# A change to a kernel

A Trainium2 kernel in Tile for eight cores. Each change is traced through the code before it is run; then its result is given, and at the end why.

## The inputs

From the reference program:

~~~python
D_MODEL = 1024
BATCH = 1
SEQ = 2048
DEPTH = 1
EPS = 1e-6
N_HEADS_ATT = 8
N_KV_HEADS = 2
HEAD_DIM_ATT = 64
GROUP_SIZE = N_HEADS_ATT // N_KV_HEADS
WINDOW = 128
BLOCK = 128
N_HEADS_M = 4
HEAD_DIM_M = 128
CHUNK = 128
CONV_WIDTH = 3
ATT_Q = N_HEADS_ATT * HEAD_DIM_ATT
ATT_KV = N_KV_HEADS * HEAD_DIM_ATT
M_W = N_HEADS_M * HEAD_DIM_M
MIX_WIDTH = ATT_Q + M_W
N_GATES = 4 * N_HEADS_M
IN_SIZES = [ATT_Q, ATT_KV, ATT_KV, M_W, M_W, M_W, M_W, N_GATES]
IN_COLS = int(sum(IN_SIZES))
IN_SPLITS = [int(s) for s in np.cumsum(IN_SIZES)[:-1]]
D_FF = ((8 * D_MODEL // 3 + 255) // 256) * 256
N_MOD = 6
kernel_name = "hymba_style_attn_mlstm_encoder_layer"
_drawn_inputs = setup_float32
def setup_float32(seed: int = 0) -> dict:
    key = jax.random.key(0)
    ks = jax.random.split(key, 20)
    nrm = lambda k, shape, scale: jax.random.normal(k, shape, jnp.float32) * scale
    gain = lambda k, shape: 1.0 + 0.02 * jax.random.normal(k, shape, jnp.float32)
    fb = jnp.linspace(3.0, 6.0, N_HEADS_M, dtype=jnp.float32)
    b_gates = jnp.concatenate([
        nrm(ks[8], (DEPTH, N_HEADS_M), 0.1),
        fb + nrm(ks[9], (DEPTH, N_HEADS_M), 0.1),
        nrm(ks[10], (DEPTH, N_HEADS_M), 0.1),
        fb + nrm(ks[11], (DEPTH, N_HEADS_M), 0.1),
    ], axis=-1)
    return {
        "x": nrm(ks[0], (BATCH, SEQ, D_MODEL), 1.0),
        "c": nrm(ks[1], (BATCH, D_MODEL), 1.0),
        "w_mod": nrm(ks[2], (DEPTH, D_MODEL, N_MOD * D_MODEL), D_MODEL ** -0.5),
        "b_mod": nrm(ks[3], (DEPTH, N_MOD * D_MODEL), 0.02),
        "g_norm1": gain(ks[4], (DEPTH, D_MODEL)),
        "w_in": nrm(ks[5], (DEPTH, D_MODEL, IN_COLS), D_MODEL ** -0.5),
        "conv_w": nrm(ks[6], (DEPTH, CONV_WIDTH, 2 * M_W), CONV_WIDTH ** -0.5),
        "conv_b": nrm(ks[7], (DEPTH, 2 * M_W), 0.02),
        "b_gates": b_gates,
        "sink": nrm(ks[12], (DEPTH, N_HEADS_ATT), 0.5),
        "g_attn_out": gain(ks[13], (DEPTH, ATT_Q)),
        "g_mlstm_out": gain(ks[14], (DEPTH, M_W)),
        "w_out": nrm(ks[15], (DEPTH, MIX_WIDTH, D_MODEL), MIX_WIDTH ** -0.5),
        "g_norm2": gain(ks[16], (DEPTH, D_MODEL)),
        "w_ffn_in": nrm(ks[17], (DEPTH, D_MODEL, 2 * D_FF), D_MODEL ** -0.5),
        "w_ffn_out": nrm(ks[18], (DEPTH, D_FF, D_MODEL), D_FF ** -0.5),
        "g_final": gain(ks[19], (D_MODEL,)),
    }
def setup_float32(seed=0):
    import zlib
    import numpy as np
    out = dict(_drawn_inputs(seed))
    spreads = {}
    factors = {'g_norm1': 6.535,
     'conv_b': 200.0,
     'sink': 8.0,
     'g_attn_out': 63.798,
     'g_mlstm_out': 100.645,
     'g_norm2': 13.715,
     'g_final': 22.283}
    for name, (base, spread) in spreads.items():
        noise = np.random.default_rng([zlib.crc32(name.encode()), seed]).standard_normal(out[name].shape)
        drawn = base * np.exp(spread * noise) if base else spread * noise
        out[name] = __import__('jax').numpy.asarray(drawn.astype(out[name].dtype))
    for name, factor in factors.items():
        out[name] = (out[name] * factor).astype(out[name].dtype)
    return out
def setup_inputs():
    return {k: jnp.asarray(v).astype(jnp.bfloat16) for k, v in setup_float32(0).items()}
~~~

## The kernel

This version passes the check below. Parts that the changes do not touch are left out, as marked.

~~~python
import ml_dtypes
import numpy as np
import concourse.bass as bass
from concourse import mybir
from concourse.libnrt import ArmIdentity, get_dma_mask_from_physical
BF = mybir.dt.bfloat16
HF = mybir.dt.float16
F32 = mybir.dt.float32
ALU = mybir.AluOpType
AF = mybir.ActivationFunctionType
G8 = [list(range(8))]
D, T, HALO, FF = 1024, 256, 128, 2816
EPS = 1e-6
# ... lines 14 to 17 left out
def _core_tables():
    tab = np.zeros((8, 8, 116), np.float32)
    i = np.arange(8)
    for r in range(8):
# ... lines 22 to 31 left out
        for rr in range(8):
            tab[r, :, 90 + rr] = (i < rr) if own_dir == 0 else (i > rr)
            for j in range(8):
                ok = j < rr if own_dir == 0 else j > rr
                tab[r, rr, 107 + j] = 0.0 if ok else NEG
# ... lines 37 to 42 left out
def kernel(tc, ins, outs):
    nc = tc.nc
    V, S, P, PE, SP = nc.vector, nc.scalar, nc.gpsimd, nc.tensor, nc.sync
# ... lines 46 to 76 left out
    with contextlib.ExitStack() as es:
        ET = mybir.EngineType
        es.enter_context(tc.manual_schedule(engines={ET.PE, ET.Activation, ET.DVE, ET.SP, ET.Pool}))
        cp = es.enter_context(tc.sbuf_pool(name="const", bufs=1))
        wp = es.enter_context(tc.sbuf_pool(name="wts", bufs=1))
        ap = es.enter_context(tc.sbuf_pool(name="act", bufs=1))
        ps = es.enter_context(tc.psum_pool(name="ps", bufs=1))
        def mm(shape=(128, 512), dt=F32, tag="mm", bufs=4, name="mmt"):
            return ps.tile(list(shape), dt, tag=tag, bufs=bufs, name=name)
        def tr(shape, dt, name):
            return mm(shape, dt, tag="tr", bufs=2, name=name)
        def ac(shape, name, dt=F32):
            return mm(shape, dt, tag="ac", bufs=2, name=name)
# ... lines 90 to 94 left out
        S.dma_start(out=cv8[:], in_=ins["c"][0].rearrange("(k p) -> k p", p=128))
# ... lines 96 to 107 left out
        P.affine_select(out=ident[:], in_=ident[:], pattern=[[-1, 128]], compare_op=ALU.is_equal, fill=0.0, base=0, channel_multiplier=1)
        vec = cp.tile([128, 128], BF, name="vec")
        P.memset(vec[:], 0.0)
        onesb = cp.tile([128, 128], BF, name="onesb")
        P.memset(onesb[:], 1.0)
        idh = cp.tile([128, 128], HF, name="idh")
        P.tensor_copy(idh[:], ident[:])
        mhalf = cp.tile([128, 8], F32, name="mhalf")
        P.memset(mhalf[:], -0.5)
        idf = cp.tile([128, 128], F32, name="idf")
        P.tensor_copy(idf[:], ident[:])
        CG2, CCW, CCB, CGA = 16, 24, 48, 56
# ... lines 120 to 127 left out
        P.memset(epst[:], EPS)
# ... lines 129 to 132 left out
        fb = cp.tile([36, 256], F32, name="fb", tag="g1", bufs=3)
# ... lines 134 to 146 left out
        def table(i, f):
            S.activation(tdum[:, i:i + 1], tsrc[:], f)
        def rstd(dst, ss, n):
            P.tensor_scalar(dst, ss, 1.0 / n, EPS, ALU.mult, ALU.add)
            P.tensor_tensor(out=dst, in0=dst, in1=mhalf[:, 0:dst.shape[1]], op=ALU.pow)
        def rstd_act(dst, ss, n):
            S.activation(dst, ss, AF.Sqrt, bias=epst[:], scale=1.0 / n)
            V.reciprocal(dst, dst)
# ... lines 155 to 157 left out
        table(0, AF.Tanh)
        c_ps = tr((128, 8), BF, "cps")
        PE.transpose(c_ps[:], cv8[:], ident[0:8, 0:8])
        S.activation(th[:], c_ps[:], AF.Tanh, scale=0.5)
        table(1, AF.Sqrt)
        V.scalar_tensor_tensor(sc0[:], th[:], 1.0, c_ps[:], ALU.add, ALU.mult)
        V.tensor_scalar(cT[:], sc0[:], 0.5, None, ALU.mult)
        mp1 = ac((128, 2), "mp1")
# ... lines 166 to 177 left out
        def load_win(key, c0, n):
# ... lines 179 to 181 left out
            SP.dma_start(out=sl, in_=w_in[0].rearrange("(k p) c -> p k c", p=128)[:, :, c0:c0 + n])
# ... lines 183 to 190 left out
        SP.dma_start(out=fl[:], in_=ftab[bass.ds(pid, 1), :].broadcast_to([128, 8]))
# ... lines 192 to 201 left out
        xtc = [mm((128, 4, 256), HF, name="xtc%d" % i) for i in range(2)]
        xth = [mm((128, 4, 256), HF, name="xth%d" % i) for i in range(2)]
        def sumsq(t):
            junk = ap.tile([128, 1024], BF, name="junk", tag="lg", bufs=3)
            if t == 2:
                V.tensor_tensor_reduce(out=junk[:], in0=xs[:, t, :], in1=xs[:, t, :], scale=1.0, scalar=0.0, op0=ALU.mult, op1=ALU.add, accum_out=ss1[:, t:t + 1])
            else:
                S.activation(junk[:], xs[:, t, :], AF.Square, accum_out=ss1[:, t:t + 1])
            S.activation(rs1[:, t:t + 1], ss1[:, t:t + 1], AF.Sqrt, bias=epst[:], scale=1.0 / D)
# ... lines 211 to 229 left out
        V.tensor_tensor(out=mc1[:], in0=mall1[:].rearrange("p r i -> p (r i)"), in1=vta[:, CBM:CBM + 16], op=ALU.add)
        A1 = cp.tile([128, 8], F32, name="A1")
        V.scalar_tensor_tensor(A1[:], mc1[:, 8:16], 1.0, vta[:, CG1:CG1 + 8], ALU.add, ALU.mult)
# ... lines 233 to 235 left out
        def xevac(src, dst, k, act):
            if act:
                S.activation(dst, src[k // 4][:, k % 4, :], AF.Identity, bias=B1[:, k:k + 1], scale=A1[:, k:k + 1])
            else:
                V.tensor_scalar(dst, src[k // 4][:, k % 4, :], A1[:, k:k + 1], B1[:, k:k + 1], ALU.mult, ALU.add)
# ... lines 241 to 244 left out
        vt = cp.tile([128, 64], F32, name="vt")
# ... lines 246 to 250 left out
        P.dma_start(out=sink[:], in_=ins["sink"][0:1, :].broadcast_to([128, 8]))
# ... lines 252 to 257 left out
        wout = []
        for g0 in range(2):
            wt = wp.tile([128, 4, 1024], BF, name="wout%d" % g0, tag="wr", bufs=5)
            SP.dma_start(out=wt[:], in_=ins["w_out"][0, g0 * 512:(g0 + 1) * 512, :].rearrange("(k p) c -> p k c", p=128))
            wout.append(wt)
        SP.dma_start(out=gfin[:], in_=ins["g_final"][:].unsqueeze(0).broadcast_to([128, 1024]))
# ... lines 264 to 268 left out
        P.tensor_scalar(dse[:, 0, 0:128], dse[:, 0, 0:128], fl[:, 2:3], None, ALU.add)
        P.tensor_scalar(dse[:, 1, 256:384], dse[:, 1, 256:384], fl[:, 3:4], None, ALU.add)
# ... lines 271 to 279 left out
        gps = ac((100, 256), "gps")
# ... lines 281 to 286 left out
        table(0, AF.Exp)
        V.tensor_scalar(fb[0:4, :], gps[0:4, :], bG[0:4], None, ALU.add)
        V.tensor_scalar(fb[32:36, :], gps[32:36, ::-1], bG[32:36], None, ALU.add)
        fa = cp.tile([36, 256], F32, name="fa", tag="g1", bufs=3)
        S.activation(fa[:], fb[:], AF.Abs)
        S.activation(fa[:], fa[:], AF.Exp, scale=-1.0)
# ... lines 293 to 297 left out
        table(2, AF.Tanh)
# ... lines 299 to 301 left out
        def q_part(m):
            qps = mm((128, 256), name="qps")
# ... lines 304 to 307 left out
        V.tensor_copy(vt[:], vt_ps[:, 0:64])
        lf = cp.tile([36, 256], F32, name="lf", tag="g1", bufs=3)
        V.scalar_tensor_tensor(lf[:], fb[:], 0.0, fa[:], ALU.min, ALU.subtract)
        bc = cp.tile([36, 256], F32, name="bc")
        V.tensor_tensor_scan(bc[:], lf[:], zer[:].broadcast_to([36, 256]), 0.0, ALU.add, ALU.add)
        kps = mm(name="kps")
        vps = mm((128, 4, 128), name="vps")
        def k_mm(c0, src):
            n = src.shape[2]
            for k in range(8):
                PE.matmul(kps[:, c0:c0 + n], wq[:, k, 0:128], src[:, k, :], start=k == 0, stop=k == 7)
# ... lines 319 to 329 left out
        S.copy(kpad[0:64, 0, :], kps[0:64, :])
        S.copy(kpad[64:128, 1, :], kps[0:64, :])
        S.copy(va[:], vps[:])
        def k_second():
            S.activation(kpad[0:64, 2, :], kps[64:128, :], AF.Copy, scale=4.0)
            S.activation(kpad[64:128, 3, :], kps[64:128, :], AF.Copy, scale=4.0)
        for c, e, f in ((0, 127, 0), (257, 128, 1)):
            V.tensor_scalar(xc[:, :, c:c + 1], xh[:, :, e:e + 1], fl[:, f:f + 1], None, ALU.mult)
        cz = cp.tile([36, 256], F32, name="cz")
        ba = cp.tile([36, 2], F32, name="ba")
        nzm = cp.tile([36, 1], F32, name="nzm")
        zn = cp.tile([36, 3, 256], F32, name="zn")
        def gate_scan():
            V.tensor_scalar(z[0:4, :], gps[64:68, :], bG[64:68], None, ALU.add)
            V.tensor_scalar(z[32:36, :], gps[96:100, ::-1], bG[96:100], None, ALU.add)
            V.tensor_tensor(out=z[:], in0=z[:], in1=bc[:], op=ALU.subtract)
            V.tensor_tensor_scan(cz[:], z[:], z[:], NEG, ALU.max, ALU.max)
            V.tensor_copy(ba[:, 0:1], bc[:, 255:256])
            V.tensor_tensor(out=ba[:, 1:2], in0=bc[:, 255:256], in1=cz[:, 255:256], op=ALU.add)
            V.tensor_scalar(nzm[:], cz[:, 255:256], -1.0, None, ALU.mult)
# ... lines 350 to 357 stand in the diff
        ptile = {}
        def conv_a(key, half, h):
            u = ap.tile([128, 258], BF, name="u_" + key, tag="u", bufs=3)
            ups = mm((128, 258), name="ups")
            for k in range(8):
                PE.matmul(ups[:], wsl[key][:, k, h * 128:(h + 1) * 128], xc[:, k, :], start=k == 0, stop=k == 7)
            S.copy(u[:], ups[:])
            c0 = ap.tile([128, 256], BF, name="c0", tag="c0", bufs=4)
            c1 = ap.tile([128, 256], BF, name="c1", tag="c1", bufs=4)
            i = half * 4 + h
            P.tensor_scalar(c0[:], u[:, 0:256], vt[:, CCW + i:CCW + i + 1], vt[:, CCB + i:CCB + i + 1], ALU.mult, ALU.add)
            P.tensor_scalar(c1[:], u[:, 2:258], vt[:, CCW + 16 + i:CCW + 17 + i], 0.0, ALU.mult, ALU.add)
            ptile[key, h] = (u, c0, c1)
        def conv_b(key, half, h):
            u, c0, c1 = ptile[key, h]
            i = half * 4 + h
            V.scalar_tensor_tensor(c0[:], u[:, 1:257], vt[:, CCW + 8 + i:CCW + 9 + i], c0[:], ALU.mult, ALU.add)
            V.tensor_tensor(out=c0[:], in0=c0[:], in1=c1[:], op=ALU.add)
            S.activation(c1[:], c0[:], AF.Tanh, scale=0.5)
        def conv_c(key, dst, h):
            u, c0, c1 = ptile[key, h]
            V.scalar_tensor_tensor(dst[:, h, :], c1[:], 1.0, c0[:], ALU.add, ALU.mult)
        def v_part(t):
            vp = mm(name="vmps")
            for k in range(8):
                PE.matmul(vp[:], xc[:, k, 1 + t * 128:129 + t * 128], wsl["vm"][:, k, :], start=k == 0, stop=k == 7)
            S.copy(vag[:, t, :, 0:128], vp[:].rearrange("p (h d) -> p h d", h=4))
        def o_part(t, hf):
            op_ = mm((128, 256), name="omps")
            cs = slice(hf * 256, (hf + 1) * 256)
            for k in range(8):
                PE.matmul(op_[:], xc[:, k, 1 + t * 128:129 + t * 128], wsl["om"][:, k, cs], start=k == 0, stop=k == 7)
            S.activation(og[:, t, cs], op_[:], AF.Tanh, scale=0.5)
# ... lines 391 to 397 stand in the diff
            sps = mm((128, 384), name="sps")
            PE.matmul(sps[:], qT[:, h // 2, t * 128:(t + 1) * 128], kpad[:, (h // 4) * 2 + h % 2, t * 128:t * 128 + 384], start=True, stop=True)
            lg = ap.tile([128, 384], F32, name="lg", tag="lg", bufs=3)
            V.tensor_tensor_reduce(out=lg[:], in0=sps[:], in1=dse[:, t, :], scale=2.0 ** -(h + 1), scalar=nsink[:, h:h + 1], op0=ALU.add, op1=ALU.min, accum_out=nmx[:, t, h:h + 1])
            return lg
        def softmax_exp(t, h, lg):
            pb = ap.tile([128, 384], HF, name="pb", tag="pb", bufs=3)
            S.activation(pb[:], lg[:], AF.Exp, bias=nmx[:, t, h:h + 1], scale=-1.0, accum_out=den[:, t, h:h + 1])
            return pb
        def pt_part(pb, act):
            tp = tr((128, 3, 128), HF, "ptp")
            for b in range(3):
                PE.transpose(tp[:, b, :], pb[:, b * 128:(b + 1) * 128], idh[:])
            pT = ap.tile([128, 3, 128], HF, name="pT", tag="pT", bufs=2)
            if act:
                S.copy(pT[:], tp[:])
            else:
                V.tensor_copy(pT[:], tp[:])
# ... lines 416 to 429 left out
                for f in fill.get(g, ()):
                    f()
                if i >= 0:
                    pv_part(i // 8, i % 8, pT, aps[i // 8])
        def att_sink(t):
            V.tensor_tensor(out=skd[:, t, :], in0=sink[:], in1=nmx[:, t, :], op=ALU.add)
            S.activation(skd[:, t, :], skd[:, t, :], AF.Exp)
        def att_end(t, aps):
            V.tensor_tensor(out=den[:, t, :], in0=den[:, t, :], in1=skd[:, t, :], op=ALU.add)
            V.reciprocal(den[:, t, :], den[:, t, :])
            att = ap.tile([128, 512], HF, name="att", tag="hn", bufs=1)
            V.tensor_tensor(out=att[:].rearrange("p (h e) -> p h e", h=8), in0=aps[:].rearrange("p (h e) -> p h e", h=8), in1=den[:, t, :].unsqueeze(2).broadcast_to([128, 8, 64]), op=ALU.mult)
            junk = ap.tile([128, 512], BF, name="junk2", tag="lg", bufs=3)
            S.activation(junk[:], att[:], AF.Square, accum_out=ssa[:, t:t + 1])
            rstd(rsa[:, t:t + 1], ssa[:, t:t + 1], 512)
# ... lines 445 to 455 stand in the diff
            for q in range(2):
                PE.matmul(ba_ps[:, q * 36:(q + 1) * 36], ba[:, q:q + 1], idf[0:36, 0:36], start=True, stop=True)
            barow = cp.tile([1, 72], F32, name="barow")
            V.tensor_copy(barow[:], ba_ps[:])
            with tc.collective(replica_groups=G8, shared_outs=[bae[:]], sems=1) as cc:
                inc = cc.remote_dma_broadcast_einops(bae[:], barow[:], remote_sem=cc.sems[0], repeat="R p f -> S (R p) f")
                cc.wait_inc(cc.sems[0], inc, acquire=[bae[:]])
        zt = cp.tile([128, 3, 2, 36], F32, name="zt")
        vw = ap.tile([128, 2, 2, 4, 129], BF, name="vw", tag="t4k")
        ktm = ap.tile([128, 2, 4, 128], BF, name="ktm", tag="ktm")
        kvs = ap.tile([128, 8, 129], BF, name="kvs", tag="kvs")
        kvr = ap.tile([128, 8, 129], BF, name="kvr")
        def z_cols():
            zp = tr((128, 2, 2, 36), F32, "ztps")
            for q in range(2):
                for t in range(2):
                    PE.transpose(zp[:, q, t, :], zn[:, q, t * 128:(t + 1) * 128], idf[0:36, 0:36])
            V.tensor_copy(zt[:, 0:2], zp[:])
        def v_weight(t, ds):
            for d in ds:
                V.tensor_tensor(out=vw[:, t, d], in0=vag[:, t], in1=zt[:, 1, t, d * 32:d * 32 + 4].unsqueeze(2).broadcast_to([128, 4, 129]), op=ALU.mult)
        def k_tok(t):
            tp = tr((128, 4, 128), BF, "ktp")
            for h in range(4):
                PE.transpose(tp[:, h, :], kf[:, h, t * 128:(t + 1) * 128], ident[:])
            if t:
                V.tensor_scalar(ktm[:, t], tp[:], 0.5, None, ALU.mult)
            else:
                S.activation(ktm[:, t], tp[:], AF.Copy, scale=0.5)
        def chunk_states():
            for g0, n in ((0, 3), (3, 3), (6, 2)):
                kvp = mm((128, 3, 129), name="kvp")
# ... lines 488 to 492 left out
                S.copy(kvs[:, g0:g0 + n, :], kvp[:, 0:n, :])
# ... lines 494 to 507 left out
        def coef1():
# ... lines 509 to 516 left out
            for q in range(2):
                V.tensor_tensor_reduce(out=oj[:], in0=bae[:, q * 36:(q + 1) * 36], in1=ct[:, 54:90], scale=1.0, scalar=0.0, op0=ALU.mult, op1=ALU.add, accum_out=own[:, q:q + 1])
            V.tensor_scalar(rb[:, 0:9], ct[:, 98:107], own[:, 0:1], None, ALU.mult)
            V.tensor_scalar(rb[:, 9:17], idf[0:8, 0:8], own[:, 1:2], None, ALU.mult)
        def coef2():
# ... lines 522 to 524 left out
            V.tensor_tensor(out=Wl[:], in0=W_ps[:], in1=ct[:, 107:116], op=ALU.add)
# ... lines 526 to 528 left out
        def coef3():
            Wt_ps = tr((128, 8), F32, "Wtps")
            PE.matmul(Wt_ps[:], e8t, Wc[:], start=True, stop=True)
            V.tensor_tensor(out=kr[:].rearrange("p (a b) -> p a b", a=8), in0=Wt_ps[:].unsqueeze(2).broadcast_to([128, 8, 16]), in1=d16t.rearrange("p (a b) -> p a b", a=8), op=ALU.mult)
# ... lines 533 to 536 left out
        def prefix_states():
            for g0, n in ((0, 3), (3, 3), (6, 2)):
                pp = mm((128, 3, 129), name="pp")
                PE.matmul(pp[:, 0:n, :], krT[:], kvr[:, g0:g0 + n, :], start=True, stop=True)
                S.copy(pst[:, g0:g0 + n, :], pp[:, 0:n, :])
# ... lines 542 to 547 left out
        def maxima1():
# ... lines 549 to 551 left out
            mb = cp.tile([36, 256], F32, name="mb", tag="g1", bufs=3)
            mbn = cp.tile([36, 256], F32, name="mbn", tag="g1", bufs=3)
            P.tensor_tensor(out=mb[:], in0=M[:], in1=bc[:], op=ALU.add)
# ... lines 555 to 557 left out
        def maxima2(mbn):
            V.tensor_scalar(nmhl[0:36, :], Mn[:], -1.0, None, ALU.mult)
            V.scalar_tensor_tensor(nmhl[64:100, :], Mn[:], -1.0, nmhl[0:36, :], ALU.mult, ALU.subtract)
            S.activation(zn[:, 2, :], mbn[:], AF.Exp, scale=-1.0)
            S.activation(be[:], Mn[:], AF.Exp, bias=mprev[:], scale=-1.0)
        def maxima3():
            zp = tr((128, 2, 36), F32, "ztp2")
            for t in range(2):
                PE.transpose(zp[:, t, :], zn[:, 2, t * 128:(t + 1) * 128], idf[0:36, 0:36])
            V.tensor_copy(zt[:, 2], zp[:])
        mc2 = cp.tile([128, 32], F32, name="mc2")
# ... lines 569 to 572 left out
        def mod2a(i0):
            if not mp2h:
                mp2h.append(tr((128, 4), F32, "mp2"))
# ... lines 576 to 581 left out
        x1T_ = []
        def xres(t):
            if not x1T_:
                x1T_.append(ap.tile([128, 8, 256], F32, name="x1T", tag="t8c"))
            xp = tr((128, 8, 128), BF, "xp")
            for m in range(8):
                PE.transpose(xp[:, m, :], xs[:, 1 + t, m * 128:(m + 1) * 128], ident[:])
            S.copy(x1T_[0][:, :, t * 128:(t + 1) * 128], xp[:])
        def scale_wout(e, g0, k):
            e.tensor_scalar(wout[g0][:, k, :], wout[g0][:, k, :], vt[:, CGA + g0 * 4 + k:CGA + g0 * 4 + k + 1], None, ALU.mult)
        def mod2b():
            V.tensor_tensor(out=mc2[:], in0=mall2[:].rearrange("p r i -> p (r i)"), in1=vta[:, CBM + 16:CBM + 48], op=ALU.add)
            V.scalar_tensor_tensor(A2[:], mc2[:, 16:24], 1.0, vt[:, CG2:CG2 + 8], ALU.add, ALU.mult)
        aps0 = ac((128, 512), "aps0")
        L = lambda f, *a: (lambda: f(*a))
        KM_, QM_ = ("km", 1), ("qm", 0)
        A = lambda c, h: L(conv_a, c[0], c[1], h)
        B = lambda c, h: L(conv_b, c[0], c[1], h)
        C = lambda c, h: L(conv_c, c[0], kf if c[1] else qf, h)
        aps1 = ac((128, 512), "aps1")
        mbh, atth = [], []
        att_all((aps0, aps1), {
# ... lines 604 to 611 stand in the diff
            8: [C(KM_, 0), B(KM_, 1), A(KM_, 3)],
            9: [C(KM_, 1), B(KM_, 2), A(QM_, 0), coef1, L(att_sink, 0)],
            10: [C(KM_, 2), B(KM_, 3), A(QM_, 1), coef2],
            11: [C(KM_, 3), B(QM_, 0), A(QM_, 2), coef3],
            12: [C(QM_, 0), B(QM_, 1), A(QM_, 3), L(k_tok, 0), lambda: mbh.append(maxima1()), coef4],
            13: [C(QM_, 1), B(QM_, 2), L(o_part, 0, 0), L(k_tok, 1)],
# ... lines 618 to 624 stand in the diff
        def load_wfi(g0):
            wt = wp.tile([128, 8, 2, 256], BF, name="wfi%d" % g0, tag="wr", bufs=5)
            if g0 == 0:
                S.copy(wt[0:1, 0, 0, 0:1], pst[0:1, 0, 0:1])
            for gu in range(2):
                SP.dma_start(out=wt[:, :, gu, :], in_=ins["w_ffn_in"][0].rearrange("(k p) c -> p k c", p=128)[:, :, gu * FF + g0 * 256:gu * FF + g0 * 256 + 256])
            wfi.append(wt)
        for g0 in range(3):
            load_wfi(g0)
        wfo = wp.tile([128, 22, 1024], BF, name="wfo", tag="wbig")
        def load_wfo(f0, n):
            SP.dma_start(out=wfo[:, f0:f0 + n, :], in_=ins["w_ffn_out"][0, f0 * 128:(f0 + n) * 128, :].rearrange("(k p) c -> p k c", p=128))
        for f0 in range(0, 16, 4):
            load_wfo(f0, 4)
        QS = 128 ** -0.5
# ... lines 640 to 642 left out
        GRPS = ((0, 3, ac), (3, 3, ac), (6, 2, mm))
# ... lines 644 to 647 left out
        def mlstm_out(t, g, st):
            g0, n, pool = GRPS[g]
            np_ = pool((128, 3, 129), name="nump")
            for i in range(n):
                h, d = (g0 + i) // 2, (g0 + i) % 2
                for c, (b, (s, _)) in enumerate([e for e in enumerate(BLK[d]) if e[1][1] == t]):
                    PE.matmul(np_[:, i, :], scd[:, h, d, b * 128:(b + 1) * 128], vag[:, s, h, :], start=c == 0, stop=False)
                PE.matmul(np_[:, i, :], qb[:, d, h, t * 128:(t + 1) * 128], cin[:, d * 4 + h, :], start=False, stop=True)
                st[0][h, d] = np_[:, i, :]
            st[1].append((np_, g0, n))
        def mlstm_rr(t, st):
            rr = cp.tile([128, 8], F32, name="rr", tag="rr", bufs=2)
            for np_, g0, n in st[1]:
                V.tensor_tensor(out=rr[:, g0:g0 + n], in0=np_[:, 0:n, 128], in1=zm[:, t, g0:g0 + n], op=ALU.max)
                V.scalar_tensor_tensor(rr[:, g0:g0 + n], np_[:, 0:n, 128], -1.0, rr[:, g0:g0 + n], ALU.mult, ALU.max)
            V.reciprocal(rr[:], rr[:])
            return rr
        dws = {}
        def intra_a(h):
            dw = ap.tile([128, 2, 384], BF, name="dw", tag="dw", bufs=2)
            for d in range(2):
                nmp = mm((128, 3, 128), name="nmp")
                for b, (s, t) in enumerate(BLK[d]):
                    PE.matmul(nmp[:, b, :], selt[:, d * 4 + h, :], nmhl[:, t * 128:(t + 1) * 128], start=True, stop=b == 1)
                    if b != 1:
                        PE.matmul(nmp[:, b, :], ident[:], mask[:, d, :], start=False, stop=True)
                n0 = (2, 1)[d] * 128
                nf = nmp[:].rearrange("p a b -> p (a b)")
                for s, sl in ((0, slice(0, n0)), (1, slice(n0, 384))):
                    S.activation(dw[:, d, sl], nf[:, sl], AF.Exp, bias=zt[:, 0, s, d * 32 + h:d * 32 + h + 1])
            dws[h] = dw
        def intra_b(h):
            for d in range(2):
                stp = mm((128, 3, 128), name="stp")
                for b, (s, t) in enumerate(BLK[d]):
                    PE.matmul(stp[:, b, :], kf[:, h, s * 128:(s + 1) * 128], qf[:, h, t * 128:(t + 1) * 128], start=True, stop=True)
                V.scalar_tensor_tensor(scd[:, h, d, :], stp[:].rearrange("p a b -> p (a b)"), QS * 0.25, dws[h][:, d, :], ALU.mult, ALU.mult)
            bps = tr((128, 2, 256), F32, "bps")
            for d in range(2):
# ... lines 687 to 715 stand in the diff
                hb = ap.tile([128, 128], F32, name="hb", tag="c1", bufs=4)
                S.activation(hb[:], st[0][h, 1][:, 0:128], AF.Copy, scale=rr[:, 2 * h + 1:2 * h + 2])
# ... lines 718 to 730 stand in the diff
            for h in range(4):
                V.scalar_tensor_tensor(hn[:, h, :], hm[:, h, :], rsh[:, t, h:h + 1], og[:, t, h * 128:(h + 1) * 128], ALU.mult, ALU.mult)
            return hn
        def mlstm_tp(t, hn):
# ... lines 735 to 772 stand in the diff
        def norm2_apply(t, rs):
            ts = slice(t * 128, (t + 1) * 128)
            for g0 in (0, 4):
# ... lines 776 to 782 stand in the diff
        AT, ML, ALL = range(0, 4), range(4, 8), range(8)
        LO, HI = range(0, 4), range(4, 8)
        sqs = [ap.tile([128, 8, 128], BF, name="sq%d" % t, tag="lg", bufs=3) for t in range(2)]
        mlstm_out(0, 2, n0)
        rr0 = mlstm_rr(0, n0)
        wa = [mm((128, 4, 128), name="wo0%d" % i) for i in range(2)]
        wo_mm(wa[0], 0, LO, AT)
        wo_mm(wa[1], 0, HI, AT)
# ... lines 791 to 810 stand in the diff
        wo_res(wb[0], 1, LO, sqs[1])
        wo_res(wb[1], 1, HI, sqs[1])
        for g0 in range(3, 5):
            load_wfi(g0)
        load_wfo(16, 4)
        load_wfo(20, 2)
        for g0 in range(5, 11):
# ... lines 818 to 824 stand in the diff
            n = sl.stop - sl.start
            fp = mm((128, 2, n), name="fp")
            for gu in range(2):
                for k in range(8):
                    PE.matmul(fp[:, gu, :], wt[:, k, gu, c:c + 128], hff[:, k, sl], start=k == 0, stop=k == 7)
            sg = ap.tile([128, 256], F32, name="sg", tag="dw", bufs=2)
            S.activation(sg[:, 0:n], fp[:, 0, :], AF.Silu)
            V.tensor_tensor(out=hT[:, f, sl], in0=sg[:, 0:n], in1=fp[:, 1, :], op=ALU.mult)
        def x1_tok(t, hf):
            tp = tr((128, 4, 128), BF, "x1p")
            for m in range(4):
                PE.transpose(tp[:, m, :], x1b[:, hf * 4 + m, t * 128:(t + 1) * 128], ident[:])
            V.tensor_copy(x1[:, t, hf * 512:(hf + 1) * 512], tp[:].rearrange("p a b -> p (a b)"))
        dg = ap.tile([128, 8, 128], HF, name="dg", tag="t4k")
# ... lines 839 to 852 stand in the diff
            ffn1(f, slice(0, 256))
            if 8 <= f < 12:
                x1_tok((f - 8) // 2, f % 2)
            if f == 12:
                V.tensor_tensor(out=dg[:], in0=idh[:].unsqueeze(1).broadcast_to([128, 8, 128]), in1=mc2[:, 24:32].unsqueeze(2).broadcast_to([128, 8, 128]), op=ALU.mult)
            if f in (14, 15):
                gate2_rows(f - 14)
        table(2, AF.Sqrt)
        ssf = cp.tile([128, 2, 3], F32, name="ssf")
        bsf = cp.tile([128, 2], F32, name="bsf")
        rsf = cp.tile([128, 2], F32, name="rsf")
        y = ap.tile([128, 2, 1024], F32, name="y", tag="t8c")
        yot = ap.tile([128, 2, 1024], BF, name="yo", tag="scd")
        for t in range(2):
            yo = yot[:, t]
            chunks = (slice(0, 512), slice(512, 768), slice(768, 1024))
            for c, cs in enumerate(chunks):
                n = cs.stop - cs.start
# ... lines 871 to 877 stand in the diff
                if c == 0:
                    V.tensor_tensor(out=y[:, t, cs], in0=y[:, t, cs], in1=gfin[:, cs], op=ALU.mult)
                if c == 1:
                    V.tensor_tensor(out=bsf[:, t:t + 1], in0=ssf[:, t, 0:1], in1=ssf[:, t, 1:2], op=ALU.add)
                    V.tensor_scalar(bsf[:, t:t + 1], bsf[:, t:t + 1], 1.0 / D, EPS, ALU.mult, ALU.add)
            S.activation(rsf[:, t:t + 1], ssf[:, t, 2:3], AF.Sqrt, bias=bsf[:, t:t + 1], scale=1.0 / D)
            V.reciprocal(rsf[:, t:t + 1], rsf[:, t:t + 1])
            S.activation(yo[:, 0:512], y[:, t, 0:512], AF.Copy, scale=rsf[:, t:t + 1])
            V.scalar_tensor_tensor(yo[:, 512:1024], y[:, t, 512:1024], rsf[:, t:t + 1], gfin[:, 512:1024], ALU.mult, ALU.mult)
        GRP = ((1, 3), (4, 4))
        land = [[wp.tile([128, 4, 1024], BF, name="land%d%d" % (t, g0), tag="wr", bufs=5) for g0 in range(2)] for t in range(2)]
        orow = out[0].rearrange("(r t p) d -> t p r d", r=8, t=2)
        with tc.collective(replica_groups=G8, shared_outs=[b[:] for a in land for b in a], sems=4) as cc:
            for arm in tc.SwitchCoreId([ET.Pool, ET.SP], n=128):
                rank, root = arm.logical % 8, arm.logical - arm.logical % 8
# ... lines 893 to 895 left out
                for t in range(2):
# ... lines 897 to 900 left out
                    else:
                        SP.dma_start(out=orow[t][:, 0, :], in_=yot[:, t])
                        for g0, (r0, n) in enumerate(GRP):
# ... lines 904 to 906 left out
~~~

## The check

Each version is built for the chip and then run in the instruction-level simulator with its race detector on. The run must end, and the outputs must be finite and agree with the reference within bounds. A version can fail by a data race, a semaphore race, a deadlock, NaN or inf, wrong values, a read of memory that it has not written, or a refusal by the build. The simulator fills memory that was never written with NaN and refuses most reads of bytes that still belong to an earlier tile. Tile gives a tile its slot at its first write; tiles of one tag take their slots in the order in which the code first writes them, while other ready work may be reordered; a deadlock over slots is found when the kernel is built.

## Change 1, to the kernel above

~~~diff
--- before.py
+++ after.py
@@ -350,8 +350,8 @@
             P.tensor_copy(zn[:, 0, :], z[:])
             P.tensor_copy(zn[32:36, 0, :], z[32:36, ::-1])
             S.activation(zn[:, 1, :], zn[:, 0, :], AF.Exp, bias=nzm[:])
-        kf = ap.tile([128, 4, 256], BF, name="kf")
-        qf = ap.tile([128, 4, 256], BF, name="qf")
+        kf = ap.tile([128, 4, 256], BF, name="kf", tag="kf")
+        qf = ap.tile([128, 4, 256], BF, name="qf", tag="qf")
         og = ap.tile([128, 2, 512], BF, name="og")
         vag = ap.tile([128, 2, 4, 129], BF, name="vag")
         P.memset(vag[:, :, :, 128:129], 1.0)
@@ -391,7 +391,7 @@
         nmx = cp.tile([128, 2, 8], F32, name="nmx")
         den = cp.tile([128, 2, 8], F32, name="den")
         skd = cp.tile([128, 2, 8], F32, name="skd")
-        mixT = ap.tile([128, 8, 256], BF, name="mixT", tag="mixT")
+        mixT = [[ap.tile([128, 4, 128], BF, name="mixT%d%d" % (t, g), tag="mixT%d%d" % (t, g)) for g in range(2)] for t in range(2)]
         ssa = cp.tile([128, 2], F32, name="ssa")
         rsa = cp.tile([128, 2], F32, name="rsa")
         def softmax(t, h):
@@ -445,11 +445,19 @@
             return att
         def att_norm(t, att):
             an = ap.tile([128, 512], BF, name="an", tag="an", bufs=1)
-            V.tensor_scalar(an[:], att[:], rsa[:, t:t + 1], None, ALU.mult)
+            if t:
+                S.activation(an[:], att[:], AF.Copy, scale=rsa[:, t:t + 1])
+                table(3, AF.Sqrt)
+            else:
+                V.tensor_scalar(an[:], att[:], rsa[:, t:t + 1], None, ALU.mult)
             tp = tr((128, 4, 128), BF, "atp")
             for m in range(4):
                 PE.transpose(tp[:, m, :], an[:, m * 128:(m + 1) * 128], ident[:])
-            V.tensor_tensor(out=mixT[:, 0:4, t * 128:(t + 1) * 128], in0=tp[:], in1=vt[:, CGA:CGA + 4].unsqueeze(2).broadcast_to([128, 4, 128]), op=ALU.mult)
+            if t:
+                for m in range(4):
+                    S.activation(mixT[t][0][:, m, :], tp[:, m, :], AF.Copy, scale=vt[:, CGA + m:CGA + m + 1])
+            else:
+                V.tensor_tensor(out=mixT[t][0][:], in0=tp[:], in1=vt[:, CGA:CGA + 4].unsqueeze(2).broadcast_to([128, 4, 128]), op=ALU.mult)
         bae = cp.tile([8, 72], F32, name="bae")
         def ba_exchange():
             ba_ps = tr((1, 72), F32, "baps")
@@ -604,8 +612,8 @@
             0: [L(q_part, 2)],
             1: [k_second, L(q_part, 3)],
             2: [L(v_part, 0), gate_scan],
-            3: [ba_exchange],
-            4: [L(v_part, 1), z_cols, L(v_weight, 0, (0,))],
+            3: [ba_exchange, L(xres, 0)],
+            4: [L(v_part, 1), z_cols, L(v_weight, 0, (0,)), L(xres, 1)],
             5: [A(KM_, 0), L(v_weight, 0, (1,))],
             6: [A(KM_, 1), L(v_weight, 1, (0,))],
             7: [B(KM_, 0), A(KM_, 2), L(v_weight, 1, (1,))],
@@ -618,7 +626,7 @@
             14: [C(QM_, 2), B(QM_, 3), L(o_part, 0, 1), chunk_states, lambda: maxima2(mbh[0])],
             15: [C(QM_, 3), L(o_part, 1, 0), L(mod2a, 0), maxima3, lambda: atth.append(att_end(0, aps0))],
             16: [L(o_part, 1, 1), L(mod2a, 2)],
-            17: [prefix_states, lambda: att_norm(0, atth[0]), mod2b],
+            17: [L(att_sink, 1), prefix_states],
         }, range(6, 14))
         P.tensor_scalar(og[:], og[:], 0.5, 0.5, ALU.mult, ALU.add)
         wfi = []
@@ -687,29 +695,27 @@
                 PE.matmul(bps[:, d, :], selt[0:36, d * 4 + h, :], be[:], start=True, stop=True)
             V.scalar_tensor_tensor(qb[:, :, h, :], bps[:], QS * 0.5, qf[:, h, :].unsqueeze(1).broadcast_to([128, 2, 256]), ALU.mult, ALU.mult)
         n0, n1 = ({}, []), ({}, [])
-        att_sink(1)
         intra_a(0)
         z_order()
+        intra_a(1)
+        att_norm(0, atth[0])
         att1 = att_end(1, aps1)
-        intra_a(1)
+        mod2b()
         intra_b(0)
         for i in range(4, 8):
             scale_wout(P, 1, i - 4)
-        xres(0)
         intra_a(2)
         intra_b(1)
         intra_a(3)
+        intra_b(2)
         mlstm_out(0, 0, n0)
+        intra_b(3)
+        x1T = x1T_[0]
         att_norm(1, att1)
-        intra_b(2)
-        xres(1)
         mlstm_out(0, 1, n0)
-        x1T = x1T_[0]
-        intra_b(3)
-        table(3, AF.Sqrt)
         ssh = cp.tile([128, 2, 4], F32, name="ssh")
         rsh = cp.tile([128, 2, 4], F32, name="rsh")
-        def mlstm_sum(t, st, rr):
+        def mlstm_sum(t, st, rr, mid=None):
             hm = ap.tile([128, 4, 128], F32, name="hm", tag="lg", bufs=3)
             hbs = []
             for h in range(4):
@@ -718,13 +724,16 @@
                 hbs.append(hb)
             for h in range(4):
                 V.scalar_tensor_tensor(hm[:, h, :], st[0][h, 0][:, 0:128], rr[:, 2 * h:2 * h + 1], hbs[h][:], ALU.mult, ALU.add)
-                if h % 2 == 0:
-                    junk = ap.tile([128, 128], BF, name="junk3", tag="junk3", bufs=2)
-                    S.activation(junk[:], hm[:, h, :], AF.Square, accum_out=ssh[:, t, h:h + 1])
+            if mid:
+                mid()
+            for h in (0, 2):
+                junk = ap.tile([128, 128], BF, name="junk3", tag="junk3", bufs=2)
+                S.activation(junk[:], hm[:, h, :], AF.Square, accum_out=ssh[:, t, h:h + 1])
             for h in (1, 3):
                 junk = ap.tile([128, 128], BF, name="junk5", tag="junk5", bufs=2)
                 V.tensor_tensor_reduce(out=junk[:], in0=hm[:, h, :], in1=hm[:, h, :], scale=1.0, scalar=0.0, op0=ALU.mult, op1=ALU.add, accum_out=ssh[:, t, h:h + 1])
-            (rstd if t else rstd_act)(rsh[:, t, :], ssh[:, t, :], 128)
+            if not t:
+                rstd_act(rsh[:, t, :], ssh[:, t, :], 128)
             return hm
         def mlstm_hn(t, hm):
             hn = ap.tile([128, 4, 128], BF, name="hn", tag="hn", bufs=1)
@@ -735,38 +744,51 @@
             tp = tr((128, 4, 128), BF, "htp")
             for m in range(4):
                 PE.transpose(tp[:, m, :], hn[:, m, :], ident[:])
-            S.copy(mixT[:, 4:8, t * 128:(t + 1) * 128], tp[:])
+            if t:
+                V.tensor_copy(mixT[t][1][:], tp[:])
+            else:
+                S.copy(mixT[t][1][:], tp[:])
         x1b = ap.tile([128, 8, 256], BF, name="x1b", tag="t8b")
         hff = ap.tile([128, 8, 256], BF, name="hff", tag="hff")
-        rs2 = ap.tile([128, 128], F32, name="rs2", tag="an", bufs=1)
-        rsc = cp.tile([128, 1], F32, name="rsc")
-        rdg = ap.tile([128, 128], F32, name="rdg", tag="junk3", bufs=2)
-        def wo_mm(w, t, ms, ks):
+        rsc = cp.tile([128, 2], F32, name="rsc")
+        def wo_mm(w, t, ms, ks, sub=range(4)):
+            for i in sub:
+                m = ms[i]
+                for k in ks:
+                    PE.matmul(w[:, i, :], wout[k // 4][:, k % 4, m * 128:(m + 1) * 128], mixT[t][k // 4][:, k % 4, :], start=k == 0 and i == 0, stop=k == 7 and i == 3)
+        def wo_res_act(w, t, ms):
             ts = slice(t * 128, (t + 1) * 128)
             for i, m in enumerate(ms):
-                for k in ks:
-                    PE.matmul(w[:, i, :], wout[k // 4][:, k % 4, m * 128:(m + 1) * 128], mixT[:, k, ts], start=k == 0 and i == 0, stop=k == 7 and i == 3)
+                wr = ap.tile([128, 128], F32, name="wr", tag="c0", bufs=4)
+                S.activation(wr[:], w[:, i, :], AF.Copy, scale=mc2[:, m:m + 1])
+                P.tensor_tensor(out=x1T[:, m, ts], in0=x1T[:, m, ts], in1=wr[:], op=ALU.add)
+        def wo_sq(t, ms, sq):
+            S.activation(sq[:, ms[0]:ms[-1] + 1, :], x1T[:, ms[0]:ms[-1] + 1, t * 128:(t + 1) * 128], AF.Square)
         def wo_res(w, t, ms, sq):
             ts = slice(t * 128, (t + 1) * 128)
             for i, m in enumerate(ms):
                 V.scalar_tensor_tensor(x1T[:, m, ts], w[:, i, :], mc2[:, m:m + 1], x1T[:, m, ts], ALU.mult, ALU.add)
-            S.activation(sq[:, ms[0]:ms[-1] + 1, :], x1T[:, ms[0]:ms[-1] + 1, ts], AF.Square)
+            wo_sq(t, ms, sq)
         def norm2_sum(sq):
             ssp = ac((128, 128), "ssp")
             for m in range(8):
                 PE.matmul(ssp[:], onesb[:], sq[:, m, :], start=m == 0, stop=m == 7)
+            rs2 = ap.tile([128, 128], F32, name="rs2", tag="an", bufs=1)
             rstd_act(rs2[:], ssp[:], D)
             P.tensor_copy(x1b[:, :, 0:128], x1T[:, :, 0:128])
             return rs2
-        def norm2_cols(sq):
+        def norm2_cols(t, sq):
             ssp = ac((128, 1), "ssc")
             for m in range(8):
                 PE.matmul(ssp[:], sq[:, m, :], onesb[:, 0:1], start=m == 0, stop=m == 7)
-            V.tensor_copy(rsc[:], ssp[:])
-            rstd(rsc[:], rsc[:], D)
-            P.tensor_copy(x1b[:, :, 128:256], x1T[:, :, 128:256])
-        def norm2_spread():
-            V.tensor_scalar(rdg[:], idf[:], rsc[:], None, ALU.mult)
+            V.tensor_scalar(rsc[:, t:t + 1], ssp[:], 1.0 / D, EPS, ALU.mult, ALU.add)
+            P.tensor_tensor(out=rsc[:, t:t + 1], in0=rsc[:, t:t + 1], in1=mhalf[:, 0:1], op=ALU.pow)
+        def norm2_diag(t):
+            rdg = ap.tile([128, 128], F32, name="rdg", tag="junk3", bufs=2)
+            V.tensor_scalar(rdg[:], idf[:], rsc[:, t:t + 1], None, ALU.mult)
+            return rdg
+        def norm2_spread(t, rdg):
+            P.tensor_copy(x1b[:, :, t * 128:(t + 1) * 128], x1T[:, :, t * 128:(t + 1) * 128])
             rsp = ac((128, 128), "rsp")
             PE.matmul(rsp[:], onesf[:], rdg[:], start=True, stop=True)
             return rsp
@@ -776,7 +798,7 @@
                 hx = ap.tile([128, 4, 128], BF, name="hx", tag="hx", bufs=2)
                 V.tensor_tensor(out=hx[:], in0=x1T[:, g0:g0 + 4, ts], in1=rs[:].unsqueeze(1).broadcast_to([128, 4, 128]), op=ALU.mult)
                 for m in range(g0, g0 + 4):
-                    if m % 4 == 1:
+                    if m % 4 in ((1, 3), (1,))[t]:
                         S.activation(hff[:, m, ts], hx[:, m - g0, :], AF.Identity, bias=mc2[:, 8 + m:9 + m], scale=A2[:, m:m + 1])
                     else:
                         V.tensor_scalar(hff[:, m, ts], hx[:, m - g0, :], A2[:, m:m + 1], mc2[:, 8 + m:9 + m], ALU.mult, ALU.add)
@@ -791,20 +813,23 @@
         hm0 = mlstm_sum(0, n0, rr0)
         for g in range(3):
             mlstm_out(1, g, n1)
+        wb = [mm((128, 4, 128), name="wo10")]
         mlstm_tp(0, mlstm_hn(0, hm0))
+        wo_mm(wb[0], 1, LO, AT, range(0, 2))
         rr1 = mlstm_rr(1, n1)
         wo_mm(wa[0], 0, LO, ML)
-        hm1 = mlstm_sum(1, n1, rr1)
-        wo_res(wa[0], 0, LO, sqs[0])
+        hm1 = mlstm_sum(1, n1, rr1, lambda: wo_res_act(wa[0], 0, LO))
         wo_mm(wa[1], 0, HI, ML)
+        wo_sq(0, LO, sqs[0])
         wo_res(wa[1], 0, HI, sqs[0])
-        wb = [mm((128, 4, 128), name="wo10"), mm((128, 4, 128), name="wo11")]
-        wo_mm(wb[0], 1, LO, AT)
+        rstd_act(rsh[:, 1, :], ssh[:, 1, :], 128)
+        wo_mm(wb[0], 1, LO, AT, range(2, 4))
+        wb.append(mm((128, 4, 128), name="wo11"))
+        wo_mm(wb[1], 1, HI, AT)
         hn1 = mlstm_hn(1, hm1)
         rs = norm2_sum(sqs[0])
         mlstm_tp(1, hn1)
         table(2, AF.Silu)
-        wo_mm(wb[1], 1, HI, AT)
         wo_mm(wb[0], 1, LO, ML)
         norm2_apply(0, rs)
         wo_mm(wb[1], 1, HI, ML)
@@ -818,7 +843,7 @@
             load_wfi(g0)
         hT = ap.tile([128, 22, 256], BF, name="hT", tag="t8a")
         x1 = ap.tile([128, 2, 1024], BF, name="x1", tag="qb")
-        g2b = ap.tile([128, 1024], F32, name="g2b", tag="mixT")
+        g2b = [ap.tile([128, 512], F32, name="g2b%d" % i, tag=("kf", "qf")[i]) for i in range(2)]
         def ffn1(f, sl):
             wt = wfi[f // 2]
             c = (f % 2) * 128
@@ -839,14 +864,16 @@
         def gate2_rows(hf):
             gp = ac((128, 512), "gp")
             PE.matmul(gp[:], onesh[:], dg[:, hf * 4:hf * 4 + 4, :], start=True, stop=True)
-            V.tensor_copy(g2b[:, hf * 512:(hf + 1) * 512], gp[:])
+            V.tensor_copy(g2b[hf][:], gp[:])
         NH = 8
         for f in range(NH):
             ffn1(f, slice(0, 128))
             if f == 2:
-                norm2_cols(sqs[1])
+                norm2_cols(1, sqs[1])
+            if f == 4:
+                rdg1 = norm2_diag(1)
             if f == 5:
-                norm2_apply(1, norm2_spread())
+                norm2_apply(1, norm2_spread(1, rdg1))
         for f in range(NH):
             ffn1(f, slice(128, 256))
         for f in range(NH, 22):
@@ -871,7 +898,7 @@
                 yp = mm((128, n), name="yp")
                 for f in range(22):
                     PE.matmul(yp[:], hT[:, f, t * 128:(t + 1) * 128], wfo[:, f, cs], start=f == 0, stop=f == 21)
-                V.tensor_tensor(out=y[:, t, cs], in0=yp[:], in1=g2b[:, cs], op=ALU.mult)
+                V.tensor_tensor(out=y[:, t, cs], in0=yp[:], in1=g2b[cs.start // 512][:, cs.start % 512:cs.start % 512 + n], op=ALU.mult)
                 V.tensor_tensor(out=y[:, t, cs], in0=y[:, t, cs], in1=x1[:, t, cs], op=ALU.add)
                 junk = ap.tile([128, 512], BF, name="junk4", tag="lg", bufs=3)
                 S.activation(junk[:, 0:n], y[:, t, cs], AF.Square, accum_out=ssf[:, t, c:c + 1])
~~~

### Trace

1. The hunks in order.
 - `kf`, `qf` get tags of their own names.
 - `mixT` is split into four [128,4,128] BF tiles.
 - `att_norm` uses ACT for t=1 and loads the Sqrt table there.
 - Fill steps 3 and 4 take `xres` (PSUM "tr", SBUF "t8c"); step 17 takes `att_sink(1)` and loses `att_norm(0)` and `mod2b`.
 - The intra section is reordered ("dw", "mm", "ac", "hn").
 - `mlstm_sum` gains `mid`; its rstd for t=1 moves out.
 - `mlstm_tp`, `wo_mm(sub)`, `wo_res_act` ("c0"), `wo_sq`, `rs2` ("an"), `rsc` [128,2] and `rdg` ("junk3") change.
 - `norm2_apply` moves one more column to ACT for t=0.
 - The output projection is reordered; `wb[0]` starts early ("mm").
 - `g2b` becomes two tiles on "kf"/"qf"; the y product is re-indexed.

2. Do the tags `kf`/`qf` hold `g2b`? `kf` is 4·256·2 = 2048 bytes and each `g2b` is 512·4 = 2048, so nothing grows. The last printed reads of both are in `intra_b(3)`. `g2b[0]` is first written by `gate2_rows(0)` at f=14, long after on V and PE. The index `[cs.start // 512][:, cs.start % 512:...+n]` gives [0][0:512], [1][0:256], [1][256:512] for the three chunks. Closed. The old `mixT` took 4096 bytes; the four parts take 1024 each.

3. Are all `mixT` parts written before they are read? [0][0] is written by V in `att_norm(0)`, [1][0] by four ACT copies in `att_norm(1)`, [0][1] by `S.copy` in `mlstm_tp(0)`, and [1][1] by `V.tensor_copy` in `mlstm_tp(1)`. `wo_mm` reads `mixT[t][k // 4][:, k % 4, :]`: k=0 gives [t][0] plane 0, k=7 gives [t][1] plane 3. The first AT use is `wo_mm(wa[0], 0, LO, AT)`, after `att_norm(0)`; `wb[0]` AT follows `att_norm(1)`; each ML use follows its `mlstm_tp`. ACT reads PSUM and writes SBUF with a [128,1] scale, which is legal.

4. Does the one-slot tag "hn" lock? Its order is att0 (step 15), att1, hn0, hn1. att1 needs att0's last reader, the V op in `att_norm(0)`. The new code places `att_norm(0, atth[0])` before `att1 = att_end(1, aps1)`, so V has finished with att0 first. att1 is read by ACT in `att_norm(1)`, before `mlstm_hn(0)`. The order is consistent.

5. Does `att_sink(1)` at step 17 read a finished `nmx`? Step 17 pairs with `pv_part` of head index 15 by the two-stage lag suggested by `if i >= 0` (the loop head is left out). All softmax calls for t=1 must come before the last pv, and Tile orders the data dependency. `skd[:,1,:]` is then read by `att_end(1)`, later.

6. "dw" has two slots. The order is a0, a1, b0, a2, b1, a3, b2, b3. a2 takes dw0 after `intra_b(0)`, a3 takes dw1 after `intra_b(1)`. `mlstm_out(0,0)` covers states 0..2, that is heads 0 and 1, produced by b0 and b1. `mlstm_out(0,1)` covers 3..5, heads 1 and 2, after b2. Group 2 (head 3) comes after b3. Closed.

7. "ac" has two slots: aps0, aps1, nump(0,0), nump(0,1), nump(1,0), nump(1,1), ssp. The first nump waits on `att_end(0)`, the second on `att_end(1)`, both issued before. The t=1 pair waits for `mlstm_sum(0)`, issued before; `ssp` comes after `mlstm_sum(1)`. No wait points forward.

8. "mm" has four slots, the tightest place. First writes: nump(0,2), wa0, wa1, nump(1,2), wb0, wb1. wb0 needs nump(0,2) free: its last read is the V/ACT work of `mlstm_sum(0)`, ahead of it. wb1 needs one slot free, at the latest wa0's: its last readers are the four ACT copies of `wo_res_act(wa[0], 0, LO)`. Those wait for `wo_mm(wa[0], 0, LO, ML)`, which stands on PE before wb1, and that waits for the copy in `mlstm_tp(0)`, which stands on ACT before `mlstm_sum(1)`. PE also issues half of wb0 before wa0's ML part; that half needs only `mixT[1][0]`, already issued. No cycle.

9. Does splitting wb0 break accumulation? `start` is set only at k=0, i=0, so one clear of the bank. i=1, then later i=2 and 3 at k=0, find bits clear and overwrite; k=1..7 add. The Trainium skill's PSUM page gives this idiom: `first_mm` on the first matmul of the bank, disjoint columns for later groups. Every other matmul between goes to another bank. Sums are right.

10. `wo_res_act`: `wr` is 128·4 = 512 bytes, equal to `c0`'s 256·2, with four slots and four tiles; the last `c0` readers are the `conv_c` calls. GpSimd adds `x1T` and `wr`, both SBUF, so its lack of PSUM access does not matter. `mc2` comes from `mod2b`, now before `intra_b(0)`. `wo_sq` on ACT waits for the GpSimd adds, which need only earlier ACT copies. Does `mid` deadlock ACT? hb copies, then wa0 copies, then squares: each input is from earlier work.

11. Normalisation for t=1: `ssh[:,1,:]` columns 0 and 2 from ACT, 1 and 3 from V, all before `rstd_act(rsh[:, 1, :], ...)`; `hn1` follows. Sqrt was loaded after `intra_a(3)`'s Exp, and Silu is requested after `norm2_sum`. `lg` order remains hm0, hm1, sq0, sq1; sq1 takes hm0's slot after `mlstm_hn(0)`.

12. `rs2` on "an" follows an1, whose transposes precede it. `rsc[:,1:2]` is written by V from PSUM, then GpSimd pow, then V `rdg` at f=4, then PE at f=5. `rdg` uses SBUF operands only. The x1b copy for t=1 at f=5 precedes `x1_tok` at f=8.

13. `xres` at steps 3 and 4: `xp` is 8·128·2 = 2048 bytes, one bank, read at once by ACT. `x1T` now claims "t8c" much earlier. Could a former tile of that tag still be needed? Any earlier holder is in left-out lines; the printed ones show only `y`, written after x1T's last use. The printed lines show no conflict.

14. Forecast: no fault was traced. The riskiest new access is wb1's first write into a reused bank; it is closed at the latest by the ACT reads in `wo_res_act`, which wait only on earlier work. The residual doubt is the early claim of "t8c".

Verdict before the run: it passes the check (chance of passing: 82 in 100).

### Result

The version passed the check.

## Why change 1 passed

A near version was refused by the build:

~~~text
ValueError: Not enough space for pool "act" with 99.53125 kb per partition, max_allocated=0 in MemoryType.SB. There was 96.40625 kb per partition left
Pool allocated at kernel.py:82
~~~

From that version to this one (the hunks that bear on the fault; 7 others are left out):

~~~diff
--- before.py
+++ after.py
@@ -351,6 +351,6 @@
             P.tensor_copy(zn[32:36, 0, :], z[32:36, ::-1])
             S.activation(zn[:, 1, :], zn[:, 0, :], AF.Exp, bias=nzm[:])
-        kf = ap.tile([128, 4, 256], BF, name="kf")
-        qf = ap.tile([128, 4, 256], BF, name="qf")
+        kf = ap.tile([128, 4, 256], BF, name="kf", tag="kf")
+        qf = ap.tile([128, 4, 256], BF, name="qf", tag="qf")
         og = ap.tile([128, 2, 512], BF, name="og")
         vag = ap.tile([128, 2, 4, 129], BF, name="vag")
@@ -816,5 +844,5 @@
         hT = ap.tile([128, 22, 256], BF, name="hT", tag="t8a")
         x1 = ap.tile([128, 2, 1024], BF, name="x1", tag="qb")
-        g2b = ap.tile([128, 1024], F32, name="g2b", tag="mixT")
+        g2b = [ap.tile([128, 512], F32, name="g2b%d" % i, tag=("kf", "qf")[i]) for i in range(2)]
         def ffn1(f, sl):
             wt = wfi[f // 2]
@@ -837,5 +865,5 @@
             gp = ac((128, 512), "gp")
             PE.matmul(gp[:], onesh[:], dg[:, hf * 4:hf * 4 + 4, :], start=True, stop=True)
-            V.tensor_copy(g2b[:, hf * 512:(hf + 1) * 512], gp[:])
+            V.tensor_copy(g2b[hf][:], gp[:])
         NH = 8
         for f in range(NH):
@@ -871,5 +899,5 @@
                 for f in range(22):
                     PE.matmul(yp[:], hT[:, f, t * 128:(t + 1) * 128], wfo[:, f, cs], start=f == 0, stop=f == 21)
-                V.tensor_tensor(out=y[:, t, cs], in0=yp[:], in1=g2b[:, cs], op=ALU.mult)
+                V.tensor_tensor(out=y[:, t, cs], in0=yp[:], in1=g2b[cs.start // 512][:, cs.start % 512:cs.start % 512 + n], op=ALU.mult)
                 V.tensor_tensor(out=y[:, t, cs], in0=y[:, t, cs], in1=x1[:, t, cs], op=ALU.add)
                 junk = ap.tile([128, 512], BF, name="junk4", tag="lg", bufs=3)
~~~

Space in the pool "act" was the place where the near version broke. In the kernel before, `g2b` (1024·4 = 4096 bytes per partition) reused the tag "mixT", whose tile held 8·256·2 = 4096 bytes. The change splits `mixT` into four tiles of 4·128·2 = 1024 bytes under the tags "mixT00" to "mixT11", which together fill the same 4096 bytes, and no tile is left under "mixT".

The near version kept `g2b` as one tile with `tag="mixT"`. That tag then named a slot of its own, 4 KiB more, and the build refused 99.53125 kb against 96.40625 left, 3.125 over.

Here `tag=("kf", "qf")[i]` puts two halves of 512·4 = 2048 bytes into the slots of `kf` and `qf`, each 4·256·2 = 2048 bytes. The other differing tiles fit existing slots: `wr` is 512 bytes on "c0", and `rs2` is 512 on the 1024 of "an". By the printed hunks the sum falls by 4 to 95.53125, which leaves 0.875 kb.

The reuse is also sound in time: the last printed readers of `kf` and `qf` are in `intra_b`, and `gate2_rows` writes the halves at f = 14 and 15. The deciding rule is that with `bufs=1` tiles of one tag share a slot and a new tag adds one; that it applies here follows from the code's tags, and the message gives the limit.

The trace in hindsight. The forecast was right. Step 2 decided it: the equal 2048-byte sizes and the reads of `kf` and `qf` ending in `intra_b(3)` are exactly what makes the `g2b` placement hold, and it also gives the 4096 and 4·1024 bytes of `mixT`. It formed no pool total and did not say that leaving `g2b` on "mixT" would have cost a new 4 KiB slot, and step 14 ranked the bank of `wb[1]` as the riskiest place instead. Step 1 miscounts one thing, without effect on the verdict: for t=0 `norm2_apply` moves two more columns to ACT, m = 3 and m = 7, one in each group of four. Steps 5 and 13 rested on left-out lines: the loop head of `att_all`, and any earlier holder of "t8c". The pass settles both doubts for the simulator; the chip is not run.

To carry over. When a tile is split and its tag renamed, look for every later tile that reused the old tag: it now claims a slot of its own if no other tile is left under that tag; moving it to a tag whose tile is as large and already dead, as here, avoids that.
